# A change to a kernel

A Trainium2 kernel in raw Bass. Each change is traced through the code before it is run; then its result is given, and at the end why.

## The inputs

From the reference program:

~~~python
D_MODEL = 1024
BATCH = 1
SEQ = 256
DEPTH = 1
DEC_BATCH = 1
DEC_SEQ = 2048
PAST_LEN = 128
ATT_HEADS = 8
KV_HEADS = 2
HEAD_DIM = 64
GQA_GROUP = ATT_HEADS // KV_HEADS
ATT_W = ATT_HEADS * HEAD_DIM
WINDOW = 128
BLOCK = 128
N_BUCKETS = 32
MAX_DIST = 128
HY_CH = D_MODEL - ATT_W
SHORT_K = 3
FILTER_HIDDEN = 64
N_BANDS = 16
POS_DIM = 1 + 2 * N_BANDS
FAST_DECAY_PCT = 0.3
SLOW_DECAY_PCT = 1.5
DECAY_TARGET = 1e-2
IN_W = 3 * HY_CH + (ATT_HEADS + 2 * KV_HEADS) * HEAD_DIM
D_FF = -(-8 * D_MODEL // (3 * 256)) * 256
EPS = 1e-6
kernel_name = "hymba_style_hyena_window_gqa_encoder"
_drawn_inputs = setup_inputs
def setup_inputs(seed: int = 0) -> dict:
    key = jax.random.key(seed)
    ks = jax.random.split(key, 24)
    nrm = lambda k, shape, s: jax.random.normal(k, shape, jnp.float32) * s
    return {
        "x_prompt": nrm(ks[0], (BATCH, SEQ, D_MODEL), 1.0),
        "x_sample": nrm(ks[1], (DEC_BATCH, DEC_SEQ, D_MODEL), 1.0),
        "norm1": 1.0 + nrm(ks[2], (DEPTH, D_MODEL), 0.02),
        "w_in": nrm(ks[3], (DEPTH, D_MODEL, IN_W), D_MODEL ** -0.5),
        "conv_w": nrm(ks[4], (DEPTH, SHORT_K, 3 * HY_CH), SHORT_K ** -0.5),
        "conv_b": nrm(ks[5], (DEPTH, 3 * HY_CH), 0.02),
        "f_w1": nrm(ks[6], (DEPTH, POS_DIM, FILTER_HIDDEN), POS_DIM ** -0.5),
        "f_b1": nrm(ks[7], (DEPTH, FILTER_HIDDEN), 0.02),
        "f_freq": 1.0 + nrm(ks[8], (DEPTH, FILTER_HIDDEN), 0.02),
        "f_w2": nrm(ks[9], (DEPTH, FILTER_HIDDEN, FILTER_HIDDEN), FILTER_HIDDEN ** -0.5),
        "f_b2": nrm(ks[10], (DEPTH, FILTER_HIDDEN), 0.02),
        "f_w3": nrm(ks[11], (DEPTH, FILTER_HIDDEN, 2 * HY_CH), FILTER_HIDDEN ** -0.5),
        "hy_skip": nrm(ks[12], (DEPTH, HY_CH), 1.0),
        "q_gain": 1.0 + nrm(ks[13], (DEPTH, HEAD_DIM), 0.02),
        "k_gain": 1.0 + nrm(ks[14], (DEPTH, HEAD_DIM), 0.02),
        "sink": nrm(ks[15], (DEPTH, ATT_HEADS), 0.5),
        "rel_bias": nrm(ks[16], (N_BUCKETS, ATT_HEADS), 0.5),
        "hy_gain": 1.0 + nrm(ks[17], (DEPTH, HY_CH), 0.02),
        "at_gain": 1.0 + nrm(ks[18], (DEPTH, ATT_W), 0.02),
        "w_out": nrm(ks[19], (DEPTH, D_MODEL, D_MODEL), D_MODEL ** -0.5),
        "norm2": 1.0 + nrm(ks[20], (DEPTH, D_MODEL), 0.02),
        "w_gate_up": nrm(ks[21], (DEPTH, D_MODEL, 2 * D_FF), D_MODEL ** -0.5),
        "w_down": nrm(ks[22], (DEPTH, D_FF, D_MODEL), D_FF ** -0.5),
    }
def setup_inputs(seed=0):
    import zlib
    import numpy as np
    out = dict(_drawn_inputs(seed))
    spreads = {}
    factors = {'conv_b': 3.008,
     'f_b1': 3.137,
     'f_freq': 5.406,
     'f_b2': 2.736,
     'q_gain': 5.386,
     'k_gain': 5.625,
     'sink': 8.0,
     'hy_gain': 5.013,
     'at_gain': 5.449,
     'norm2': 5.226}
    for name, (base, spread) in spreads.items():
        noise = np.random.default_rng([zlib.crc32(name.encode()), seed]).standard_normal(out[name].shape)
        drawn = base * np.exp(spread * noise) if base else spread * noise
        out[name] = __import__('jax').numpy.asarray(drawn.astype(out[name].dtype))
    for name, factor in factors.items():
        out[name] = (out[name] * factor).astype(out[name].dtype)
    return out
~~~

## The kernel

This version passes the check below. Parts that the changes do not touch are left out, as marked.

~~~python
import math
from contextlib import ExitStack
import concourse.bass as bass
from concourse import mybir
P = 128
D = 1024
KT = D // P
LS, LP = 2048, 256
T = LS + LP
NTT = T // P
CH = 384
NCH = T // CH
HY = 512
CT = HY // P
HEADS, KVH, HD = 8, 2, 64
# ... lines 16 to 18 left out
NOCT = P // 8
# ... lines 20 to 34 left out
class Room:
# ... lines 36 to 38 left out
    def sb(self, name, shape, dt=F32):
        return self.ctx.enter_context(self.nc.sbuf_tensor(f"{self.tag}_{name}", shape, dt))
    def ps(self, name, shape):
        return self.ctx.enter_context(self.nc.psum_tensor(f"{self.tag}_{name}", shape, F32))
    def sem(self, name):
        if self.spare:
            return self.spare.pop()
        self.own.append(self.ctx.enter_context(self.nc.semaphore(f"{self.tag}_{name}")))
        return self.own[-1]
    def sems(self, name, n):
        return [self.sem(f"{name}{i}") for i in range(n)]
# ... lines 50 to 61 left out
def triple(pe, out, still, moving, start, stop, goes_on=False):
    pe.matmul(out, still[0], moving[0], start=start, stop=False, skip_group_check=goes_on)
    pe.matmul(out, still[0], moving[1], start=False, stop=False, skip_group_check=goes_on)
    return pe.matmul(out, still[1], moving[0], start=False, stop=stop, skip_group_check=goes_on)
# ... lines 66 to 81 left out
class Place:
    def __init__(self, nc, tag, base):
        self.nc, self.tag, self.end = nc, tag, base
    def sb(self, name, shape, dt=F32):
        size = 4 * math.prod(shape[1:]) if dt != BF16 else 2 * math.prod(shape[1:])
        held = self.nc.alloc_sbuf_tensor_at(f"{self.tag}_{name}", shape, dt, offset=self.end)
        self.end += (size + 31) // 32 * 32
        return held
def front(nc, ctx, early, x, w_in, norm1, conv, gains, block_ones, ident_in, z, f_w1, f_w2, f_w3, f_cols, skip, decay, fwd, inv, p_fwd, p_inv, dft16,
# ... lines 91 to 94 left out
    HT = T // 2
# ... lines 96 to 158 left out
    def course(now, norm_rows, weights, turn, u_turn, first_half, second_half, evict):
# ... lines 160 to 170 left out
        for r in range(ROUNDS):
            end = units_of(r) - 1
# ... lines 173 to 217 left out
    def nothing(*_):
        pass
    r = Room(nc, ctx, "pr")
    pr = Place(nc, "pr", SB0)
# ... lines 222 to 228 left out
    gbc_at = pr.end
# ... lines 230 to 236 left out
    cx_at = pr.end
    cx = pr.sb("cx", [P, 2, 2, CH + 2])
    ust_at = pr.end
    ust = pr.sb("ust", [P, 2, 3, P])
    g16 = pr.sb("g16", [P, 3, 2, P], F32R)
    fi = Place(nc, "fi", pr.end)
# ... lines 243 to 262 left out
    fs = Place(nc, "fs", pr.end)
    sa = fs.sb("a", [P, 2, 4, HY])
    sahi = fs.sb("ahi", [P, 2, 4, HY], F32R)
    salo = fs.sb("alo", [P, 2, 4, HY], F32R)
    sout = fs.sb("out", [P, 2, 2, HY])
    ur = Place(nc, "ur", fs.end)
# ... lines 269 to 271 left out
    uhi = ur.sb("uhi", [P, 2, HY], F32R)
    ulo = ur.sb("ulo", [P, 2, HY], F32R)
    ptable = ur.sb("ptable", [P, 2, 2, 2 * LP], F32R)
    qe = Place(nc, "pr", ur.end)
# ... lines 276 to 284 stand in the diff
    pb = hs.sb("pb", [P, 2, HY])
    crossed = hs.sb("crossed", [P, 2, HY])
    g4 = Place(nc, "sp", g4_at).sb("g4", [P, 3, 2, P], F32R)
    qp = Place(nc, "pr", hs.end)
# ... lines 289 to 291 left out
    he = Place(nc, "sp", fs.end)
    yhi = he.sb("yhi", [P, 2, 2, HY], F32R)
    yf = Place(nc, "sp", he.end).sb("yf", [P, 2, 2, HY])
# ... lines 295 to 297 left out
    ir = Place(nc, "ir", pr.end)
# ... lines 299 to 302 left out
    rows_at = ir.end
    rows = ir.sb("rows", [P, 2, HY])
    bias = ir.sb("bias", [P, HEADS, CH])
    bias_end = ir.end
    kept_on = Place(nc, "am", qp.end)
    early_q = kept_on.sb("q", [P, HEADS, P])
    early_k = kept_on.sb("kk", [P, 2, 2, 2, T // 3], F32R)
    br = Place(nc, "br", qe.end - 4 * 2 * 2 * CH - 16928)
# ... lines 311 to 315 left out
    kvst = [Place(nc, "pr", at).sb(name, [P, 2, CH], F32R) for name, at in (("kvst_a", ust_at), ("kvst_b", gbc_at))]
    t_in, t_summed, t_out = r.sems("t_in", 2), r.sem("t_summed"), r.sems("t_out", 2)
    TP, TB = 28, 3
    blocks = Place(nc, "tw", 221408).sb("blocks", [P, TB, 4, P])
# ... lines 320 to 325 left out
    gen = held.ps("gen", [P, 4, 512])
    gbc_in, ident_here, consts = r.sem("gbc_in"), r.sem("ident_here"), r.sem("consts")
    set_up, warm, gain_ready, edge_high, edge_low = r.sem("set_up"), r.sem("warm"), r.sem("gain_ready"), r.sem("edge_high"), r.sem("edge_low")
    x_in = r.sems("x_in", 5)
# ... lines 330 to 332 left out
    raw_in, w_high, w_low = r.sems("raw_in", 2), r.sem("w_high"), r.sem("w_low")
    unit_done, hyena_out, other_out = r.sem("unit_done"), r.sem("hyena_out"), r.sem("other_out")
    centred, tapped, gated = r.sem("centred"), r.sem("tapped"), r.sem("gated")
    u_turned, u_copied, u_stored = r.sem("u_turned"), r.sem("u_copied"), r.sems("u_stored", 2)
    x0_out, q_out, v_turned = [r.sems("x0_out_a", 2), r.sems("x0_out_b", 2)], r.sems("q_out", 2), r.sems("v_turned", 1)[0]
# ... lines 338 to 340 left out
    hidden, phased, wrapped, waved = f.sem("hidden"), f.sem("phased"), f.sems("wrapped", 2), f.sem("waved")
# ... lines 342 to 345 left out
    dec_in, table_in = f.sems("dec_in", 2), f.dma_sems("table_in", 2)
    spectral, copied_a, copied_v = f.sem("spectral"), f.sem("copied_a"), f.sem("copied_v")
    stored = f.dma_sems("stored", 2)
    g_in, a_in, a_high, a_low = f.dma_sem("g_in"), f.sems("a_in", 4), f.sem("a_high"), f.sem("a_low")
    eighths, out_a, out_v, k_stored = f.sem("eighths"), f.sem("out_a"), f.sem("out_v"), f.dma_sems("k_stored", 2)
    y = Room(nc, ctx, "hy")
# ... lines 352 to 358 stand in the diff
    z_in, z_high, z_low, itab_in = y.sems("z_in", 2), y.sem("z_high"), y.sem("z_low"), y.dma_sems("itab_in", 2)
    inverse_done, rows_copied = y.sem("inverse_done"), y.sem("rows_copied")
    k_high, k_low, v_high, v_low = (y.sem(n) for n in ("k_high", "k_low", "v_high", "v_low"))
    kv_stored = y.dma_sems("kv_stored", 2)
    masked, hot_in, row_sum, row_copied, row_out, fallen_in, flipped, bias_out = (
        y.sem(n) for n in ("masked", "hot_in", "row_sum", "row_copied", "row_out", "fallen_in", "flipped", "bias_out"))
    handed_on, q_first, k_first = y.sem("handed_on"), y.sem("q_first"), y.dma_sem("k_first")
    free_again = f.own + [*us_in, u_high, u_low, u_spectral, uo_re, uo_im, *ha_in, *hk_in, ha_high, ha_low, h_spectral, y_summed, y_high,
# ... lines 367 to 373 left out
    mlp = gen[0:64, 0:3, 0:CH]
    NJ = NOCT + 2
    def whole(w):
        return w % 2 == 1 and w < 2 * N2
    def thirds(tile64):
# ... lines 379 to 384 stand in the diff
        return 16 + 64 * (o // 2) if o % 2 == 0 else 64 * (o // 2 + 1)
    def half_of(tile64, half):
        return tile64[:, HT * half:HT * half + HT]
    def side(now, wave, wave_mid, wave_end, made_step, weigh_step, prompt, first_eighth, eighth,
# ... lines 389 to 428 left out
        for t in range(NOCT):
# ... lines 430 to 462 left out
    def sync(sp, opening):
# ... lines 464 to 486 left out
        def constants():
            for dst, src in ((cw[:], conv), (gq[:], gains), (ones[:], block_ones)):
                sp.dma_start(dst, src).then_inc(consts, 16)
            for dst, src in ((zt[:], z), (w1[:], f_w1), (w2[:], f_w2), (cols[:], f_cols), (w3in[0:64, 0], f_w3[:, 0:HY]),
                             (w3in[0:64, 1], f_w3[:, HY:2 * HY]), (w3in[64:128, 1], f_w3[:, HY:2 * HY])):
                sp.dma_start(dst, src).then_inc(f_consts, 16)
# ... lines 493 to 584 left out
        def eighth(t, c):
            if 2 * t + c + 4 < 2 * NOCT:
# ... lines 587 to 589 left out
                sp.wait_ge(u_low, t - 1)
            src = u_samples[t] if t < N2 else u_rows[t * P:(t + 1) * P, :]
            sp.dma_start(us[:, t % 2, :], src).then_inc(us_in[t % 2], 16)
        def first_u():
            for s in range(2):
# ... lines 595 to 634 stand in the diff
            sp.dma_start(iz[:, t % 2].rearrange("p q c -> p (q c)"), z_dram[:, 8 * t:8 * t + 8, :]).then_inc(z_in[t % 2], 16)
        def first_z():
            for o in (NJ - 2, NJ - 3):
                sp.wait_ge(zo_stored[o % 2], z_stores(o))
            bring_z(0)
# ... lines 640 to 675 left out
    def gpsimd(pool, opening):
# ... lines 677 to 688 left out
        def evict(rd, i, c):
            if rd < NG:
                sum_blocks(event(rd, i, c) - 2)
            if rd < NG and i % 2:
                n = CH + 2 if split_chunk(rd, c) else CH
                pool.wait_ge(hyena_out, hyena_number(rd, i, c) + 1)
                pool.tensor_tensor(cx[:, 1, c, 0:n], cx[:, 0, c, 0:n], cx[:, 1, c, 0:n], ALU.mult).then_inc(gated, 1)
        def wave(half, layer):
            if half == 0:
                if layer == 0:
# ... lines 699 to 702 left out
                    pool.tensor_scalar(w3[64:128, 0, :], w3in[64:128, 1, :], -1.0, None, ALU.mult).then_inc(w3_sum, 1)
# ... lines 704 to 715 left out
        def store_part(w):
            pool.wait_ge(copied_a, w + 1)
            pool.wait_ge(copied_v, w + 1)
            if w < 2 * N2:
                dst = f_dram[w // 2, :, w % 2 * 2 * HY:(w % 2 + 1) * 2 * HY]
            else:
                dst = kp_dram[w - 2 * N2]
            pool.dma_start(dst, out[:, w % 2].rearrange("p a c -> p (a c)")).then_inc(stored[w % 2], 16)
# ... lines 724 to 737 left out
        def store_k(t):
            pool.wait_ge(out_a, t + 1)
            pool.wait_ge(out_v, t + 1)
            pool.dma_start(k_dram[t], sout[:, t % 2].rearrange("p a c -> p (a c)")).then_inc(k_stored[t % 2], 16)
# ... lines 742 to 752 left out
        def first_u():
            store_k(NOCT - 1)
        def store_u(t):
            pool.wait_ge(uo_re, t + 1)
            pool.wait_ge(uo_im, t + 1)
            pool.dma_start(a_dram[t], uo[:, t % 2].rearrange("p q c -> p (q c)")).then_inc(uo_stored[t % 2], 16)
        def u_step(t):
# ... lines 760 to 763 left out
            if t == 0:
                pool.wait_ge(eighths, 2 * NOCT)
# ... lines 766 to 768 left out
            if t == 4:
                pool.wait_ge(g_in, 16 * 3)
                for way in range(2):
                    for a, b in ((0, 0), (0, 1), (1, 0), (1, 1)):
                        m = 0 if a == b else (1, 2)[(a + way) % 2]
                        rows64 = slice(64 * a, 64 * a + 64)
                        to = g16[rows64, way, :, 64 * b:64 * b + 64].rearrange("p s (k c) -> p s k c", c=4)
                        pool.tensor_copy(to, g4[rows64, m].bitcast(F32).rearrange("p s (k c) -> p s k c", c=8)[:, :, :, 0:4]).then_inc(g_stacked, 1)
        def product_step(j):
            if j == 0:
                for d in range(2):
                    pool.wait_ge(uo_stored[d], 8 * N2)
# ... lines 781 to 786 stand in the diff
                for c in range(2):
                    pool.tensor_tensor(yf[:, j % 2, c, :], pa[:, c, :], pb[:, c, :], ALU.add).then_inc(y_summed, 1)
                return
# ... lines 790 to 796 stand in the diff
            if o == 0:
                pool.dma_start(y_rows[LS:T].rearrange("(q p) c -> p q c", p=P), zo[:, 0]).then_inc(zo_stored[0], 16)
                return
            for c in range(2):
                for d in range(2):
                    pool.dma_start(quads(z_dram[o - 1], c)[:, :, HY * d:HY * d + HY], zo[64 * d:64 * d + 64, o % 2, c]).then_inc(zo_stored[o % 2], 16)
        def bring_itab(t):
            pool.dma_start(itab[:, t % 2].rearrange("p a b c -> p (a b c)"), inv[t]).then_inc(itab_in[t % 2], 16)
        def first_z():
            store_z(NJ - 2)
# ... lines 807 to 828 left out
        pool.dma_start(g16[:], dft16).then_inc(g_in, 16)
# ... lines 830 to 833 left out
    def tensor(pe, opening):
# ... lines 835 to 844 left out
        def idle_turns(n):
            zeros = out[:, 0, 0, :].bitcast(BF16)
            for _ in range(n):
                pe.matmul(gen[:, 3, 0:CH], zeros[:, 0:P], zeros[:, P:P + CH], start=True, stop=True)
# ... lines 849 to 941 left out
        def transform(w):
# ... lines 943 to 946 left out
            for c in range(2):
# ... lines 948 to 950 left out
                triple(pe, gen[:, 2 + c, :], (table[:, t % 2, 0, o], table[:, t % 2, 1, o]),
                       (hhi[:, t % 2, w % 2], hlo[:, t % 2, w % 2]), True, True).then_inc(spectral, 1)
        def made_step(t):
            if 2 <= t < N2 + 2:
                transform(2 * (t - 2))
            if t < NTT:
# ... lines 957 to 962 left out
                for d in range(2):
                    last = triple(pe, gen[:, d, :], (fhi[:, t % 2], flo[:, t % 2]), (w3hi[:, d], w3lo[:, d]), True, True)
# ... lines 965 to 968 left out
        def prompt(k):
            pe.wait_ge(h_low, NTT)
            for c in range(2):
                pe.wait_ge((copied_a, copied_v)[c], 2 * N2 + k)
                for n in range(2):
                    pe.wait_ge(table_in[n], 16 * (N2 // 2) + 32 * (k + 1))
                    o = slice(c * P, (c + 1) * P)
                    last = triple(pe, gen[:, 2 + c, :], (table[:, n, 0, o], table[:, n, 1, o]), (hhi[:, n, c], hlo[:, n, c]), n == 0, n == 1)
                last.then_inc(spectral, 1)
        def eighth(t, c):
# ... lines 979 to 985 left out
            for n, (m, q) in enumerate((((0, 0), (2, 1)), ((1, 2), (0, 3)))[c]):
                last = triple(pe, gen[:, 2 * (t % 2) + c, :], (g16[:, m, 0], g16[:, m, 1]), (sahi[:, t % 2, q], salo[:, t % 2, q]), n == 0, n == 1)
            last.then_inc(eighths, 1)
        def u_step(t):
            if t < 2:
                pe.wait_ge(out_a, NOCT - 1 + t)
                pe.wait_ge(out_v, NOCT - 1 + t)
            pe.wait_ge(ut_in[t % 2], 16 * (t // 2) + 16)
            pe.wait_ge(u_low, t + 1)
            for c in range(2):
# ... lines 996 to 998 left out
                triple(pe, gen[:, 2 * (t % 2) + c, :], (ut[:, t % 2, 0, o], ut[:, t % 2, 1, o]), (uhi[:, t % 2], ulo[:, t % 2]), True, True).then_inc(u_spectral, 1)
        def product_step(j):
# ... lines 1001 to 1004 left out
                pe.wait_ge(uo_im, N2)
            if j >= 2:
                pe.wait_ge(ha_low, j - 1)
                pe.wait_ge(product, products(j))
# ... lines 1009 to 1015 stand in the diff
                    pe.wait_ge(product, 2 * j - 1 + c)
                for n in range(2):
                    o = slice(c * LP + j * P, c * LP + (j + 1) * P)
                    last = triple(pe, gen[:, c, :], (ptable[:, n, 0, o], ptable[:, n, 1, o]), (uhi[:, n], ulo[:, n]), n == 0, n == 1)
                last.then_inc(h_spectral, 1)
        def return_step(j):
# ... lines 1022 to 1026 left out
            for c in range(2):
                if j >= 2:
                    pe.wait_ge(z_copied, 2 * (j - 2) + c + 1)
                if j < 2:
                    for n in range(2):
                        o = slice(c * P, (c + 1) * P)
                        last = triple(pe, gen[:, 2 + c, :], (pinv[:, j, n, 0, o], pinv[:, j, n, 1, o]), (yhi[:, j % 2, n], ylo[:, j % 2, n]),
                                      j + n == 0, j + n == 2)
                else:
                    last = triple(pe, gen[:, 2 + c, :], (g16[:, 1, 0], g16[:, 1, 1]), (yhi[:, j % 2, c], ylo[:, j % 2, c]), True, True)
                last.then_inc(returned, 1)
        def z_step(t):
            if t < 2:
                pe.wait_ge(product, products(NJ))
                pe.wait_ge(z_copied, 2 * (NJ - 1))
# ... lines 1042 to 1045 left out
            for c in range(2):
                last = triple(pe, gen[:, t % 2, :], (itab[:, t % 2, 0, c], itab[:, t % 2, 1, c]), (zhi[:, t % 2, c, :], zlo[:, t % 2, c, :]), c == 0, c == 1)
            last.then_inc(inverse_done, 1)
            if t == 2:
                pe.wait_ge(hot_in, 32)
                pe.matmul(gen[0:HEADS, 2, :], brow[:], hot[:], start=True, stop=True).then_inc(row_sum, 1)
            if 6 <= t < 6 + HEADS:
                turn_bias(t - 6)
        def turn_bias(n):
# ... lines 1055 to 1059 left out
            pe.matmul(gen[:, 2 + n % 2, 0:CH], fl[:], fallen[:, n, :], start=True, stop=True).then_inc(flipped, 1)
# ... lines 1061 to 1067 left out
    def scalar(act, opening):
# ... lines 1069 to 1077 left out
        def weights(n):
# ... lines 1079 to 1081 left out
            act.copy(whi[:, n % 2], raw[:, n % 2]).then_inc(w_high, 1)
        def turn(rd, j):
            q = turn_number(rd, j)
            if rd and j < 2:
                act.wait_ge(unit_done, 2 * first_unit(rd) - 1)
                if j == 0 and rd != NG:
                    act.copy(xhi[:, :, 0:1], xhi[:, :, GT * P:GT * P + 1].bitcast(F32)).then_inc(edge_high, 1)
# ... lines 1089 to 1093 left out
            elif j < GT:
                for h in range(2):
                    act.wait_ge(x_turned, 2 * q + h + 1)
                    act.copy(xs[:, n % 5, 512 * h:512 * h + 512], turned[:, h, :]).then_inc(x_copied, 1)
            for h in range(2):
# ... lines 1099 to 1104 left out
                if j == GT:
                    act.copy(xhi[:, 4 * h:4 * h + 4, GT * P + 1:GT * P + 2], got[:, :, 0:1]).then_inc(x_high, 1)
                else:
                    act.copy(xhi[:, 4 * h:4 * h + 4, place(rd, j):place(rd, j) + P], got).then_inc(x_high, 1)
        def u_turn(e):
            was = v_event(e - 3)
            if was is not None:
# ... lines 1112 to 1114 left out
                act.copy(v_part(kvst[c], 0), turned[:, c, 0:CH].rearrange("p (j g c) -> p j g c", j=3, g=2)).then_inc(v_high, 1)
# ... lines 1116 to 1121 left out
            act.copy(ust[:, m % 2], turned[:, m % 2, 0:CH].rearrange("p (j c) -> p j c", j=3)).then_inc(u_copied, 1)
# ... lines 1123 to 1127 left out
        def evict(rd, i, c):
# ... lines 1129 to 1148 left out
            if j == 0:
                for s in range(2):
                    act.wait_ge(k_stored[s], 8 * NOCT)
                act.wait_ge(eighths, 2 * NOCT)
            if i == 7:
                sums_out(act)
                dst = vc[:, c, :]
                if rd > NG:
                    act.wait_ge(v_turned, 2 * (rd - NG) - 1 + c)
            else:
                dst = qc[:, m % 3, :]
# ... lines 1160 to 1164 left out
            if i < 7:
# ... lines 1166 to 1168 left out
                act.activation(sq[:, m % 2, :], dst, ACT.Square).then_inc(squared, 1)
            if 10 * (rd - NG) < m <= 10 * (rd - NG + 1):
                root(m - 1)
            if i == 7:
# ... lines 1173 to 1181 left out
                act.copy(kvst[c][:, 0, :], oc[:, c, :]).then_inc(k_high, 1)
        def wave(half, layer):
            if half == 0 and layer == 0:
                act.wait_ge(w3_sum, 4)
                act.copy(w3hi[:], w3[:]).then_inc(w3_high, 1)
        def wave_end(half, layer):
# ... lines 1188 to 1198 left out
            act.copy(feat[64:128, t, 0:1], feat[0:64, t, 0:1]).then_inc(feat_first, 1)
# ... lines 1200 to 1202 left out
        def feature_high(t):
            if t >= 2:
                act.wait_ge(made, t - 1)
            act.copy(fhi[:, t % 2, :], feat[:, t, :]).then_inc(f_high, 1)
        def part_out(w):
# ... lines 1208 to 1210 left out
            act.copy(out[:, w % 2, 0, :], gen[:, 2, :]).then_inc(copied_a, 1)
            if whole(w):
                act.wait_ge(spectral, 2 * w + 2)
                act.copy(out[:, w % 2, 1, :], gen[:, 3, :]).then_inc(copied_v, 1)
        def made_step(t):
            if t:
# ... lines 1217 to 1219 left out
                act.copy(hhi[:, (t - 1) % 2], h[:]).then_inc(h_high, 1)
# ... lines 1221 to 1229 left out
        def eighth_high(n):
# ... lines 1231 to 1234 left out
            act.copy(sahi[:, n // 2 % 2, o], sa[:, n // 2 % 2, o]).then_inc(a_high, 1)
# ... lines 1236 to 1238 left out
        def eighth(t, c):
            if t + 1 < NOCT:
# ... lines 1241 to 1246 left out
            act.copy(sout[:, t % 2, 0, :], gen[:, 2 * (t % 2), :]).then_inc(out_a, 1)
        def u_part(t):
# ... lines 1249 to 1251 left out
            act.copy(uhi[:, t % 2], us[:, t % 2]).then_inc(u_high, 1)
        def first_u():
            u_part(0)
        def u_step(t):
            u_part(t + 1)
            act.wait_ge(u_spectral, 2 * t + 1)
            if t >= 2:
                act.wait_ge(uo_stored[t % 2], 16 * (t // 2))
            act.copy(uo[:, t % 2, 0, :], gen[:, 2 * (t % 2), :]).then_inc(uo_re, 1)
            if t == N2 - 1:
                u_part(t + 2)
        def octet_high(t):
# ... lines 1264 to 1270 stand in the diff
                for s in range(2):
                    act.wait_ge(uo_stored[s], 8 * N2)
            if j >= 2:
# ... lines 1274 to 1289 stand in the diff
            if j >= 1:
                o = j - 1
                for c in range(2):
                    act.wait_ge(returned, 2 * j + c + 1)
                    if o >= 2:
                        act.wait_ge(zo_stored[o % 2], z_stores(o - 2))
                    act.copy(zo[:, o % 2, c, :], gen[:, 2 + c, :]).then_inc(z_copied, 1)
        def z_part(t):
# ... lines 1298 to 1300 left out
            act.copy(zhi[:, t % 2], iz[:, t % 2]).then_inc(z_high, 1)
        def z_parts():
            z_part(0)
        def z_step(t):
# ... lines 1305 to 1309 left out
            act.copy(rows[:, t % 2, :], gen[:, t % 2, :]).then_inc(rows_copied, 1)
# ... lines 1311 to 1317 left out
    def vector(dve, opening):
        def norm(n):
# ... lines 1320 to 1324 left out
            dve.scalar_tensor_tensor(xs[:, n % 5, :], xs[:, n % 5, :], stat[:, n % 2, 2:3], gbc[:], ALU.mult, ALU.mult).then_inc(scaled, 1)
# ... lines 1326 to 1349 left out
        def finish(m):
# ... lines 1351 to 1359 left out
            dve.scalar_tensor_tensor(oc[:, m % 2, :], qc[:, m % 3, :], gain, rt[:, m % 2, :], ALU.mult, ALU.mult).then_inc(normed, 1)
        def evict(rd, i, c):
            if is_hyena(rd, i):
# ... lines 1363 to 1367 left out
                dve.scalar_tensor_tensor(to, acc[:, c, 0:n], w[:, 0:1], to, ALU.mult, ALU.add).then_inc(tapped, 1)
                dve.wait_ge(tapped, j + 1)
                dve.scalar_tensor_tensor(to, acc[:, c, 2:2 + n], w[:, 2:3], to, ALU.mult, ALU.add).then_inc(hyena_out, 1)
# ... lines 1371 to 1381 left out
        def wave(half, layer):
            if half == 0 and layer == 0:
                dve.wait_ge(consts, 16 * 3)
                dve.tensor_scalar(gq[:, 0:1], gq[:, 0:1], HD ** -0.5, None, ALU.mult).then_inc(gain_ready, 1)
# ... lines 1386 to 1390 left out
            dve.tensor_scalar(thirds(a), mlp, cols[:, 2 * layer:2 * layer + 1], cols[:, 1:2], ALU.add, ALU.mult).then_inc(phased, 1)
            dve.wait_ge(phased, n + 1)
            dve.tensor_scalar(w, a, 0.15915494309189535, ROUNDER, ALU.mult, ALU.add).then_inc(wrapped[half], 1)
            dve.wait_ge(wrapped[half], 4 * layer + 1)
            dve.tensor_scalar(w, w, -ROUNDER, None, ALU.add).then_inc(wrapped[half], 1)
        def wave_mid(half, layer):
# ... lines 1397 to 1401 left out
            dve.scalar_tensor_tensor(a, w, -TWO_PI_HI, a, ALU.mult, ALU.add).then_inc(wrapped[half], 1)
            dve.wait_ge(wrapped[half], 4 * layer + 3)
            dve.scalar_tensor_tensor(a, w, -TWO_PI_LO, a, ALU.mult, ALU.add).then_inc(wrapped[half], 1)
# ... lines 1405 to 1410 left out
        def part_out(w):
# ... lines 1412 to 1416 left out
            dve.tensor_copy(out[:, w % 2, 1, :], gen[:, 3, :]).then_inc(copied_v, 1)
# ... lines 1418 to 1422 left out
        def weigh_step(t):
# ... lines 1424 to 1426 left out
            if t < NTT:
# ... lines 1428 to 1431 left out
                dve.tensor_tensor(h[:, 0, :], gen[:, 0, :], dec[:, t % 2, :], ALU.mult).then_inc(weighed, 1)
# ... lines 1433 to 1436 left out
                dve.tensor_tensor(h[:, 1, :], gen[:, 1, :], dec[:, t % 2, :], ALU.mult).then_inc(weighted, 1)
# ... lines 1438 to 1448 left out
        def eighth(t, c):
            if t + 1 < NOCT:
# ... lines 1451 to 1456 left out
            dve.tensor_copy(sout[:, t % 2, 1, :], gen[:, 2 * (t % 2) + 1, :]).then_inc(out_v, 1)
# ... lines 1458 to 1462 left out
        def u_step(t):
            u_part(t + 1)
            dve.wait_ge(u_spectral, 2 * t + 2)
            if t >= 2:
                dve.wait_ge(uo_stored[t % 2], 16 * (t // 2))
            dve.tensor_copy(uo[:, t % 2, 1, :], gen[:, 2 * (t % 2) + 1, :]).then_inc(uo_im, 1)
            if t == N2 - 1:
# ... lines 1470 to 1505 stand in the diff
        def z_part(t):
            dve.wait_ge(z_high, t + 1)
            dve.tensor_tensor(zlo[:, t % 2], iz[:, t % 2], zhi[:, t % 2].bitcast(F32), ALU.subtract).then_inc(z_low, 1)
        def z_parts():
# ... lines 1510 to 1512 left out
        def z_step(t):
            if t + 1 < N2:
                z_part(t + 1)
            if t == 2:
                dve.wait_ge(row_sum, 1)
                dve.tensor_copy(rel[:], gen[0:HEADS, 2, :]).then_inc(row_copied, 1)
            if 6 <= t < 6 + HEADS:
                dve.wait_ge(flipped, t - 5)
                dve.tensor_copy(bias[:, t - 6, :], gen[:, 2 + t % 2, 0:CH]).then_inc(bias_out, 1)
# ... lines 1522 to 1576 left out
def mixers(nc, ctx, middle, spare, carried, steps, sink, w_hy, w_at, hy_gain, at_gain, qk_dram, k2_dram, v2_dram, y_rows, x0_dram, x, h_dram, norm2, xt_dram, used_up):
# ... lines 1578 to 1583 left out
        return P if n in (0, NS) else 0
# ... lines 1585 to 1587 left out
        return sum(units(m) for m in range(n))
# ... lines 1589 to 1617 left out
    z1.end = 82304
# ... lines 1619 to 1651 left out
    consts, gains_in, set_up, w_in, w_high, w_low = r.sem("consts"), r.sem("gains_in"), r.sem("set_up"), r.sems("w_in", 2), r.sem("w_high"), r.sem("w_low")
    k_in, v_in, q_in, q_high, q_low = r.sems("k_in", 2), r.sems("v_in", 3), r.sem("q_in"), r.sem("q_high"), r.sem("q_low")
# ... lines 1654 to 1657 left out
    y_in, x0_in, y_turned, gated = r.sems("y_in", 2), r.sems("x0_in", 2), r.sem("y_turned"), r.sem("gated")
    yh_high, yh_low, ya_high, ya_low = (r.sem(n) for n in ("yh_high", "yh_low", "ya_high", "ya_low"))
    squared, gathered, summed, rooted, recips = (r.sem(n) for n in ("squared", "gathered", "summed", "rooted", "recips"))
    powers, rooted2, recips2, scaled2, x_turned, x_kept, x_out = (*(r.sem(n) for n in ("powers", "rooted2", "recips2", "scaled2", "x_turned", "x_kept")), r.sems("x_out", 2))
    handed_on, paired_up = r.sem("handed_on"), r.sem("paired_up")
    h_in, mixed, added, stored = r.sems("h_in", 2), r.sem("mixed"), r.sem("added"), r.dma_sems("stored", 2)
# ... lines 1664 to 1759 left out
    def gpsimd(pool):
        def bring_k(c):
            if c == 2:
                pool.wait_ge(scored, 8 * 7)
            o = slice(c * T // 3, (c + 1) * T // 3)
            for d in range(2):
                pool.dma_start(kk[64 * d:64 * d + 64, c % 2].rearrange("p b g c -> p (b g) c"), k_parts[:, :, o]).then_inc(k_in[c - 1], 16)
# ... lines 1767 to 1777 left out
        def scale(n):
            pool.wait_ge(rd_copied, n + 1)
            pool.wait_ge(outed, 2 * n + 2)
            pool.tensor_tensor(ao[:, n % 2], ao[:, n % 2], rdt[:], ALU.mult).then_inc(scaled, 1)
# ... lines 1782 to 1807 left out
        def scale_row(t):
# ... lines 1809 to 1811 left out
            pool.tensor_scalar(xs[:], hx[:, t % 2, :], scale2[:, t % 2, 2:3], None, ALU.mult).then_inc(scaled2, 1)
# ... lines 1813 to 1856 left out
    def tensor(pe):
# ... lines 1858 to 1864 left out
        def score_head(n, h):
# ... lines 1866 to 1878 left out
            while at < k0 + nk:
                c, end = at // 6, min(k0 + nk, at // 6 * 6 + 6)
# ... lines 1881 to 2113 left out
    def vector(dve):
# ... lines 2115 to 2150 left out
        def gate(t):
# ... lines 2152 to 2156 left out
            dve.tensor_tensor(yp[:], turn[:, banks[("y", t)], :].rearrange("p (k c) -> p k c", k=CT), x0[:, t % 2], ALU.mult).then_inc(gated, 1)
# ... lines 2158 to 2162 left out
        def add(t, a):
# ... lines 2164 to 2168 left out
            dve.scalar_tensor_tensor(hx[:, t % 2, o], mix[:, a % 2, :], norms[:, t % 2, 2 + m:3 + m], hx[:, t % 2, o], ALU.mult, ALU.add).then_inc(added, 1)
# ... lines 2170 to 2172 left out
        def keep(t, q):
# ... lines 2174 to 2178 left out
            dve.tensor_tensor(xt[:, t % 2, 4 * q:4 * q + 4, :], turn[:, banks[("x", t, q)], :].rearrange("p (k c) -> p k c", k=4),
                              gain2[:, 4 * q:4 * q + 4, :].to_broadcast([P, 4, P]), ALU.mult).then_inc(x_kept, 1)
        def weight_low(k):
            dve.wait_ge(w_high, k + 1)
            dve.scalar_tensor_tensor(wlo[:, k, :], weight_rows(k), gain[:, k:k + 1], whi[:, k, :].bitcast(F32), ALU.mult, ALU.subtract).then_inc(w_low, 1)
        def opening(part):
            if part == 0:
# ... lines 2186 to 2190 left out
                dve.tensor_scalar(nsk[:], sk[:], -1.0, None, ALU.mult).then_inc(set_up, 1)
# ... lines 2192 to 2261 left out
def swiglu(nc, ctx, spare, done, xt_dram, xsum_dram, dsum_dram, h_dram, w_gate_up, w_down, y):
# ... lines 2263 to 2266 left out
    HT = WT // 2
# ... lines 2268 to 2277 left out
    EARLY, FIRST_LATE = 7, 1
# ... lines 2279 to 2289 left out
    DR, AR = 3, 2
# ... lines 2291 to 2311 left out
    ahi = [at(f"ahi{i}", [P, HT], (130720, 68224)[i], F32R) for i in range(AR)]
    alo = [at(f"alo{i}", [P, HT], (132256, 227520)[i], F32R) for i in range(AR)]
# ... lines 2314 to 2326 left out
    w_in, w_summed, w_high, w_low = r.sems("w_in", 2), r.sem("w_summed"), r.sem("w_high"), r.sem("w_low")
    x_in, x_summed, x_summed_too, x_high, x_low = r.sems("x_in", 7), r.sem("x_summed"), r.sem("x_summed_too"), r.sem("x_high"), r.sem("x_low")
    piece_in, piece_summed, piece_out = r.dma_sem("piece_in"), r.sem("piece_summed"), r.dma_sem("piece_out")
    late_in, late_summed, late_out = r.sem("late_in"), r.sem("late_summed"), r.sem("late_out")
    d_in, d_high, d_low = r.sems("d_in", DR), r.sem("d_high"), r.sem("d_low")
    a_summed, a_high, a_low = r.sem("a_summed"), r.sem("a_high"), r.sem("a_low")
    lowered, added, h_in = r.sem("lowered"), r.sem("added"), r.sems("h_in", 4)
# ... lines 2334 to 2366 left out
    def sync(sp):
# ... lines 2368 to 2425 left out
        def store_late(q, odd):
# ... lines 2427 to 2431 left out
            for i in range(2):
                dst = dsum_dram[2 * i:2 * i + 2, :, EARLY + n // 4, o:o + P]
                sp.dma_start(dst.rearrange("x p c -> p x c"), late[i][:]).then_inc(late_out, 16)
        def bring_d(q, k):
            if q < 0 or q >= NQ:
                return
            n = step_of(q, k)
            if n == 0:
                sp.wait_ge(mixed, 4 * NTT)
            if n == 1:
                sp.wait_ge(row_scaled, NTT)
                for s in range(2):
                    sp.wait_ge(h_out[s], 8 * NTT)
            if EARLY <= q < NC and k in SUM_DOWN:
                sp.wait_ge(late_out, 32 * 4 * (q - EARLY + 1))
            if n >= DR:
                sp.wait_ge(lowered, n - DR + 1)
            f = 2 * (q % NC)
            if k in RAW_DOWN:
                row, half = RAW_DOWN[k]
                src = w_down[:, f + row, 512 * half:512 * half + 512]
            else:
                src = dsum_dram[SUM_DOWN[k], :, q % NC, :]
            sp.dma_start(din[d_slot(n)][:], src).then_inc(d_in[n % DR], 16)
# ... lines 2456 to 2488 left out
        def main(close):
            for w in (A11, S3, A22, A12):
                bring_w(1, w)
            for q in range(NQ):
# ... lines 2493 to 2502 left out
                bring_d(q - 1, 3)
                bring_d(q - 1, 4)
# ... lines 2505 to 2507 left out
                bring_d(q - 1, 5)
# ... lines 2509 to 2515 left out
                if q == 0:
                    bring_d(q, 0)
# ... lines 2518 to 2523 left out
                bring_d(q - 1, 6)
# ... lines 2525 to 2528 left out
                if q:
                    bring_d(q, 0)
# ... lines 2531 to 2537 left out
                if q:
                    bring_d(q, 1)
# ... lines 2540 to 2545 left out
                store_piece(q, 1)
                store_late(q, 1)
                if turned(q):
                    store(g - 1, C21)
# ... lines 2550 to 2558 stand in the diff
                store(NG - 1, c)
            sp.wait_ge(stored, 16 * NT * 4 * NG)
        return (ahead_weights, ahead_rows), main
    def gpsimd(pool):
# ... lines 2563 to 2605 left out
        def temper(q, c):
# ... lines 2607 to 2609 left out
            pool.tensor_tensor(block, block, silu[c][:], ALU.mult).then_inc(tempered, 1)
# ... lines 2611 to 2627 left out
        def last_low(k):
# ... lines 2629 to 2631 left out
            pool.tensor_tensor(alo[n % AR][:], acts[:, STILL[k]], ahi[n % AR][:].bitcast(F32), ALU.subtract).then_inc(a_low, 1)
# ... lines 2633 to 2661 left out
    def tensor(pe):
        def product(s, at):
# ... lines 2664 to 2736 left out
    def scalar(act):
        def keep(s, n):
# ... lines 2739 to 2741 left out
            act.copy(kept[n][:], bank(X)).then_inc(copied, 1)
# ... lines 2743 to 2751 left out
        def weight_high(s, part):
# ... lines 2753 to 2755 left out
            if part == 0:
# ... lines 2757 to 2759 left out
                act.copy(whi[p][:, 0:3], wraw[p][:, 0:3]).then_inc(w_high, 1)
            else:
                act.wait_ge(w_summed, 4 * s + 4)
                act.copy(whi[p][:, 3:7], wraw[p][:, 3:7]).then_inc(w_high, 1)
        def down_high(q, k):
# ... lines 2765 to 2768 left out
            act.copy(dhi[d_slot(n)][:], din[d_slot(n)][:]).then_inc(d_high, 1)
# ... lines 2770 to 2777 left out
            act.copy(ahi[n % AR][:], acts[:, STILL[k]]).then_inc(a_high, 1)
        def row_high(g, x):
# ... lines 2780 to 2785 left out
            act.copy(xhi[x][:], xraw[x][:]).then_inc(x_high, 1)
# ... lines 2787 to 2844 left out
    def vector(dve):
# ... lines 2846 to 2857 left out
        def corner_straight(q):
# ... lines 2859 to 2863 left out
            dve.tensor_tensor(acts[:, HELD[C21]], silu[C21][:], bank(X), ALU.mult).then_inc(straight, 1)
# ... lines 2865 to 2871 left out
        def down_low(q, k):
# ... lines 2873 to 2880 left out
            dve.tensor_tensor(alo[n % AR][:], acts[:, STILL[k]], ahi[n % AR][:].bitcast(F32), ALU.subtract).then_inc(a_low, 1)
# ... lines 2882 to 3007 left out
def build(nc, given, y):
# ... lines 3009 to 3012 left out
    f_dram, k_dram = scratch(nc, "f_dram", (N2, P, 4 * HY)), scratch(nc, "k_dram", (NOCT, P, 2 * HY))
    kp_dram, row_dram = scratch(nc, "kp_dram", (2, P, 2 * HY)), scratch(nc, "row_dram", (HEADS, 512))
    a_dram, z_dram = scratch(nc, "a_dram", (N2, P, 2 * HY)), scratch(nc, "z_dram", (NOCT, P, 2 * HY))
# ... lines 3016 to 3136 left out
~~~

## The check

Each version is built for the chip and then run in the instruction-level simulator with its race detector on. The run must end, and the outputs must be finite and agree with the reference within bounds. A version can fail by a data race, a semaphore race, a deadlock, NaN or inf, wrong values, a read of memory that it has not written, or a refusal by the build. The simulator fills memory that was never written with NaN and refuses most reads of bytes that still belong to an earlier tile.

## Change 1, to the kernel above

~~~diff
--- before.py
+++ after.py
@@ -276,9 +276,9 @@
     oc = qe.sb("oc", [P, 2, CH])
     vc = qe.sb("vc", [P, 2, CH])
     hs = Place(nc, "sp", pr.end)
-    ha = hs.sb("a", [P, 2, 2, HY])
-    alo = Place(nc, "sp", hs.end - 4 * 2 * 2 * HY).sb("alo", [P, 2, 2, HY], F32R)
-    hk = hs.sb("k", [P, 2, 2, 2, HY])
+    ha = hs.sb("a", [P, 3, 2, HY])
+    alo = Place(nc, "sp", hs.end - 4 * 3 * 2 * HY).sb("alo", [P, 3, 2, HY], F32R)
+    hk = hs.sb("k", [P, 3, 2, HY])
     ahi = hs.sb("ahi", [P, 2, 2, HY], F32R)
     g4_at = hs.end
     pa = hs.sb("pa", [P, 2, HY])
@@ -352,7 +352,7 @@
     us_in, ut_in, ptable_in, pinv_in = y.sems("us_in", 2), y.dma_sems("ut_in", 2), y.dma_sem("ptable_in"), y.dma_sem("pinv_in")
     u_high, u_low, u_spectral, uo_re, uo_im = (y.sem(n) for n in ("u_high", "u_low", "u_spectral", "uo_re", "uo_im"))
     uo_stored, zo_stored, rows_stored = y.dma_sems("uo_stored", 2), y.dma_sems("zo_stored", 2), y.dma_sems("rows_stored", 2)
-    ha_in, hk_in, ha_high, ha_low = y.sems("ha_in", 2), y.sems("hk_in", 2), y.sem("ha_high"), y.sem("ha_low")
+    ha_in, hk_in, ha_high, ha_low = y.sems("ha_in", 2), y.sems("hk_in", 3), y.sem("ha_high"), y.sem("ha_low")
     h_spectral, product, y_summed, y_high, y_low = (y.sem(n) for n in ("h_spectral", "product", "y_summed", "y_high", "y_low"))
     returned, z_copied = y.sem("returned"), y.sem("z_copied")
     g_stacked, swapped = y.sem("g_stacked"), y.sem("swapped")
@@ -379,6 +379,14 @@
         return tile64.rearrange("p (a c) -> p a c", a=3)
     def quads(rows8, c):
         return rows8.rearrange("(n h k) x -> h n k x", h=2, k=4)[c]
+    def spectrum(j, imaginary=0):
+        return j if j < 2 else 2 * j - 2 + imaginary
+    def spectrum_in(u):
+        return sum(16 if v < 2 else 64 for v in range(u % 3, u + 1, 3))
+    def spectrum_used(u):
+        if u < 2:
+            return products(u + 1)
+        return products((u + 1) // 2 + 1) if u % 2 else products((u + 2) // 2) + 2
     def products(j):
         return 2 * min(j, 2) + 3 * max(j - 2, 0)
     def z_stores(o):
@@ -595,40 +603,45 @@
                 sp.wait_ge(u_stored[s], 16 * NU // 2)
             bring_u(0)
             bring_u(1)
-        def bring_k(j):
-            if j >= 2:
-                sp.wait_ge(product, products(j - 1))
-            if j < 2:
-                sp.dma_start(hk[:, j, 0].rearrange("p q c -> p (q c)"), kp_dram[j]).then_inc(hk_in[j], 16)
-                return
+        def bring_k(u):
+            if u >= 3:
+                sp.wait_ge(product, spectrum_used(u - 3))
+            if u < 2:
+                sp.dma_start(hk[:, u].rearrange("p q c -> p (q c)"), kp_dram[u]).then_inc(hk_in[u], 16)
+                return
+            t, o = (u - 2) // 2, HY * (u % 2)
             for c in range(2):
                 for d in range(2):
-                    sp.dma_start(hk[64 * d:64 * d + 64, j % 2, c].rearrange("p q c -> p (q c)"), quads(k_dram[j - 2], c)).then_inc(hk_in[j % 2], 16)
+                    sp.dma_start(hk[64 * d:64 * d + 64, u % 3, c], quads(k_dram[t], c)[:, :, o:o + HY]).then_inc(hk_in[u % 3], 16)
         def bring_octet(t):
             if t == 0:
                 for s in range(2):
                     sp.wait_ge(uo_stored[s], 8 * N2)
-            if t >= 2:
-                sp.wait_ge(h_spectral, 2 * t + 2)
+            if t >= 3:
+                sp.wait_ge(h_spectral, 2 * t)
             for c in range(2):
                 for d in range(2):
-                    sp.dma_start(ha[64 * d:64 * d + 64, t % 2, c], a_dram[:, 8 * t + 4 * c:8 * t + 4 * c + 4, HY * d:HY * d + HY]).then_inc(ha_in[t % 2], 16)
+                    sp.dma_start(ha[64 * d:64 * d + 64, t % 3, c], a_dram[:, 8 * t + 4 * c:8 * t + 4 * c + 4, HY * d:HY * d + HY]).then_inc(ha_in[t % 2], 16)
         def u_step(t):
             bring_u(t + 2)
             if t == N2 - 2:
                 for s in range(2):
                     sp.wait_ge(k_stored[s], 8 * NOCT)
-                bring_k(0)
-                bring_k(1)
+                for u in range(3):
+                    bring_k(u)
         def product_step(j):
             if j == 0:
-                bring_octet(0)
-                bring_octet(1)
-            elif 2 <= j < NOCT:
-                bring_octet(j)
+                for t in range(3):
+                    bring_octet(t)
+                return
+            if 2 <= j < NJ - 1:
+                bring_k(spectrum(j + 1))
+            if 2 <= j < NOCT - 1:
+                bring_octet(j + 1)
+            if j < NJ - 1:
+                bring_k(spectrum(j + 1, 1))
         def return_step(j):
-            if -1 <= j < NJ - 3:
-                bring_k(j + 3)
+            pass
         def bring_z(t):
             if t >= 2:
                 sp.wait_ge(z_low, t - 1)
@@ -781,6 +794,8 @@
             if j == 1:
                 pool.wait_ge(h_spectral, 4)
                 pool.dma_start(pinv[:], p_inv).then_inc(pinv_in, 16)
+            if j >= 4:
+                store_z(j - 4)
             pool.wait_ge(product, products(j + 1))
             if j >= 2:
                 pool.wait_ge(returned, 2 * j - 2)
@@ -790,7 +805,7 @@
             pool.tensor_tensor(yf[:, j, 0, :], pa[:, 0, :], pb[:, 1, :], ALU.subtract).then_inc(y_summed, 1)
             pool.tensor_tensor(yf[:, j, 1, :], pa[:, 1, :], pb[:, 0, :], ALU.add).then_inc(y_summed, 1)
         def return_step(j):
-            if j >= 2:
+            if j >= NJ - 2:
                 store_z(j - 2)
         def store_z(o):
             pool.wait_ge(z_copied, 2 * o + 2)
@@ -1009,7 +1024,7 @@
                 if j == 2:
                     pe.wait_ge(g_stacked, 8)
                 for c in range(2):
-                    triple(pe, gen[:, c, :], (g16[:, 0, 0], g16[:, 0, 1]), (ahi[:, j % 2, c], alo[:, j % 2, c]), True, True).then_inc(h_spectral, 1)
+                    triple(pe, gen[:, c, :], (g16[:, 0, 0], g16[:, 0, 1]), (ahi[:, j % 2, c], alo[:, (j - 2) % 3, c]), True, True).then_inc(h_spectral, 1)
                 return
             for c in range(2):
                 if j:
@@ -1264,7 +1279,7 @@
             act.wait_ge(ha_in[t % 2], 64 * (t // 2) + 64)
             if t >= 2:
                 act.wait_ge(h_spectral, 2 * t + 2)
-            act.copy(ahi[:, t % 2], ha[:, t % 2]).then_inc(ha_high, 1)
+            act.copy(ahi[:, t % 2], ha[:, t % 3]).then_inc(ha_high, 1)
         def y_part(j):
             act.wait_ge(y_summed, 2 * j + 2)
             if j == 0:
@@ -1274,16 +1289,16 @@
                 act.wait_ge(returned, 2 * j - 2)
             act.copy(yhi[:, j % 2], yf[:, j % 2]).then_inc(y_high, 1)
         def product_step(j):
-            if j:
-                y_part(j - 1)
             if j >= 2:
                 for c in range(2):
                     act.wait_ge(h_spectral, 2 * j + 1 + c)
                     act.wait_ge(product, products(j) + c)
                     act.activation(crossed[0:64, c], gen[64:128, c, :], ACT.Copy, scale=-1.0).then_inc(swapped, 1)
                     act.copy(crossed[64:128, c], gen[0:64, c, :]).then_inc(swapped, 1)
-            if 1 <= j < NJ - 1:
-                octet_high(j - 1)
+            if j < NOCT:
+                octet_high(j)
+            if j:
+                y_part(j - 1)
         def return_step(j):
             if j == NJ - 2:
                 y_part(NJ - 1)
@@ -1470,36 +1485,35 @@
                 u_part(t + 2)
         def octet_low(t):
             dve.wait_ge(ha_high, t + 1)
-            dve.tensor_tensor(alo[:, t % 2], ha[:, t % 2], ahi[:, t % 2].bitcast(F32), ALU.subtract).then_inc(ha_low, 1)
+            dve.tensor_tensor(alo[:, t % 3], ha[:, t % 3], ahi[:, t % 2].bitcast(F32), ALU.subtract).then_inc(ha_low, 1)
         def y_part(j):
             dve.wait_ge(y_high, j + 1)
             dve.tensor_tensor(ylo[:, j % 2], yf[:, j % 2], yhi[:, j % 2].bitcast(F32), ALU.subtract).then_inc(y_low, 1)
         def product_step(j):
+            dve.wait_ge(hk_in[spectrum(j) % 3], spectrum_in(spectrum(j)))
+            if j:
+                dve.wait_ge(y_summed, 2 * j)
             if j < 2:
-                if j:
-                    y_part(j - 1)
-                    octet_low(j - 1)
-                    dve.wait_ge(y_summed, 2 * j)
                 if j == 0:
                     dve.wait_ge(g_stacked, 8)
-                dve.wait_ge(hk_in[j % 2], 16)
                 for c, dst in enumerate((pa, pb)):
                     dve.wait_ge(h_spectral, 2 * j + c + 1)
                     by = gen[:, c:c + 1, :].to_broadcast([P, 2, HY])
-                    dve.tensor_tensor(dst[:], hk[:, j, 0], by, ALU.mult).then_inc(product, 1)
-                return
-            dve.wait_ge(hk_in[j % 2], 64 * (j // 2) + 16)
-            dve.wait_ge(y_summed, 2 * j)
-            dve.wait_ge(h_spectral, 2 * j + 2)
-            for c in (1, 0):
-                if c == 0:
-                    dve.wait_ge(swapped, 4 * j - 6)
-                dve.tensor_tensor(pa[:, c], hk[:, j % 2, c, 0], gen[:, c, :], ALU.mult).then_inc(product, 1)
-            y_part(j - 1)
-            dve.wait_ge(swapped, 4 * j - 4)
-            dve.tensor_tensor(pb[:], hk[:, j % 2, :, 1], crossed[:], ALU.mult).then_inc(product, 1)
-            if j < NJ - 1:
-                octet_low(j - 1)
+                    dve.tensor_tensor(dst[:], hk[:, j], by, ALU.mult).then_inc(product, 1)
+            else:
+                u, v = spectrum(j), spectrum(j, 1)
+                dve.wait_ge(h_spectral, 2 * j + 2)
+                for c in (1, 0):
+                    if c == 0:
+                        dve.wait_ge(swapped, 4 * j - 6)
+                    dve.tensor_tensor(pa[:, c], hk[:, u % 3, c], gen[:, c, :], ALU.mult).then_inc(product, 1)
+                dve.wait_ge(swapped, 4 * j - 4)
+                dve.wait_ge(hk_in[v % 3], spectrum_in(v))
+                dve.tensor_tensor(pb[:], hk[:, v % 3], crossed[:], ALU.mult).then_inc(product, 1)
+            if j < NOCT:
+                octet_low(j)
+            if j:
+                y_part(j - 1)
         def return_step(j):
             if j == NJ - 2:
                 y_part(NJ - 1)
@@ -2550,9 +2564,10 @@
                 if q == 0:
                     close(1)
                     bring_d(q, 1)
+                bring_d(q, 2)
+                if q == 0:
                     for c in (C11, C12, C22, C21):
                         bring_h(0, c)
-                bring_d(q, 2)
             for k in range(3, NK):
                 bring_d(NQ - 1, k)
             for c in STORES:
~~~

### Trace

1. The hunks, in order.
- Layout: `ha` and `alo` become [P, 3, 2, HY], `hk` becomes [P, 3, 2, HY], and `alo` is still laid over `ha`.
- Semaphores: `hk_in` goes from 2 to 3. `ha_in` stays at 2.
- Helpers: `spectrum`, `spectrum_in` and `spectrum_used` are new.
- Sync: `bring_k` works by half spectrum, `bring_octet` by `t % 3`, three octets are issued at step 0, and `return_step` is empty.
- Pool: `store_z` moves into `product_step` for j >= 4, and `return_step` keeps the tail.
- PE: `alo` is read at `(j - 2) % 3`.
- Scalar: `ha[:, t % 3]`, `octet_high(j)` one step earlier, `y_part` last.
- Vector: `alo` and `ha` by `t % 3`, `hk` by `u % 3`, `octet_low(j)` one step earlier.
- swiglu sync: `bring_d(q, 2)` goes before `bring_h`.

2. Layout. HY = 512, fp32. Old: `ha` 2·2·512·4 = 8192, `hk` 2·2·2·512·4 = 16384, sum 24576. New: `ha` 12288 and `hk` 12288, sum 24576. `ahi`, `g4_at`, `pa` and everything behind keep their addresses. `alo` at `hs.end - 4 * 3 * 2 * HY` = `hs.end` - 12288 lies exactly on `ha`. No space question remains.

3. Are the `hk` slots safe? `u` = 0, 1 are the prompt spectra. For j >= 2, `spectrum(j)` = 2j-2 and its partner is 2j-1.
- u = 3 (sync step 1) waits for `spectrum_used(0)` = products(1) = 2, which is both step 0 products.
- u = 4 (step 2) waits for `spectrum_used(1)` = products(2) = 4, step 1 done.
- u = 5 (step 2) waits for `spectrum_used(2)` = products(2)+2 = 6, the two `pa` products of step 2, the only readers of u = 2.
- u = 6 (step 3) waits for `spectrum_used(3)` = products(3) = 7, the `pb` product.

In general step j brings 2j after products(j) and 2j+1 after products(j)+2, so the reader is always finished. The counts are `spectrum_in(2)` = 64, `spectrum_in(3)` = 16+64 = 80 and `spectrum_in(4)` = 80, and `hk_in[u % 3]` has one transfer group in flight because the slot wait precedes each refill. The last is u = 2(NJ-1)-1, brought at j = NJ-2. These hold.

4. Are the `ha` slots safe as memory? Octet t is read by PE at step t+2, after which `h_spectral` is 2(t+2)+2 = 2t+6. `bring_octet(t)` refills the slot of t-3, read at step t-1, count 2t. The line `sp.wait_ge(h_spectral, 2 * t)` for t >= 3 matches. The in-place `alo` write by `octet_low(t-3)` precedes that matmul through `ha_low`. The bytes themselves are protected.

5. Is `ha_in` still sound? Sync step 0 now runs `for t in range(3): bring_octet(t)`. Octets 0, 1 and 2 are issued in a row, with no wait between them except the `uo_stored` one at t == 0, since `if t >= 3` guards the other. Each octet is four DMAs with `.then_inc(ha_in[t % 2], 16)`.
- Octet 0 goes to `ha_in[0]`, four times 16.
- Octet 1 goes to `ha_in[1]`.
- Octet 2 goes to `ha_in[0]` again, four times 16, into slot 2.

The scalar consumer of octet 0 runs `act.wait_ge(ha_in[t % 2], 64 * (t // 2) + 64)`, which is `ha_in[0] >= 64`. Eight DMAs worth up to 128 are then in flight on that semaphore. The value 64 can be reached by, say, three DMAs of octet 0 and one of octet 2, or by partial engine increments from all eight. `act.copy(ahi[:, 0], ha[:, 0])` may then read a quarter of `ha` that has not landed.

6. Does any other line order octet 2 behind octet 0's arrival? The old guard, `if t >= 2: sp.wait_ge(h_spectral, 2 * t + 2)`, held octet 2 until octet 0 had been multiplied, so each semaphore carried one octet. That is the removed wait. All eight DMAs come from the same issuing engine, but the Trainium skill's DMA page says completion is not FIFO per issuing engine, and that two DMAs in flight sharing one semaphore let a wait pass before the first has landed; it asks for one semaphore per in-flight slot. Nothing closes this.

7. Does it recur? At sync step j, `bring_octet(j + 1)` waits for `h_spectral` 2j+2. For j = 2 that is octet 3 on `ha_in[1]`, with a wait of 6. By then PE step 2 has run, which needed `ha_low` 1, so only octet 0 is known to be consumed; octet 1 on `ha_in[1]` is waited for by `octet_high(1)` at scalar step 1. Scalar step 2's swaps feed products, not PE step 2, and PE step 2's wait on products(2) = 4 does not by itself cover `octet_high(1)` unless the vector queue passed `octet_low(0)` first. So the later trips are close too, but step 5 already suffices: octets 0 and 2 overlap on every schedule.

8. Deadlock? Vector step j: products, then `octet_low(j)` waits for `ha_high` j+1, from scalar `octet_high(j)`, which needs `h_spectral` 2j+2 (PE step j) and octet j, issued at sync step j-1. Then `y_part(j-1)` waits for scalar `y_part(j-1)`, which needs `y_summed` 2j from pool step j-1. Pool step j needs products(j+1), issued by vector before those waits. PE step j needs `ha_low` j-1 and products(j), both from earlier steps. Sync step j needs only products(j)+2 and `h_spectral` 2j+2. No cycle appears among the printed lines.

9. `ahi[:, t % 2]` is rewritten after `h_spectral` 2t+2, that is, after octet t-2's matmul at step t. The earlier start of `octet_high(0)` touches `ahi` inside the former `sahi`; the PE finished the eighths before the `u_spectral` increments that the scalar engine already waited for. This closes.

10. Pool: `store_z(j - 4)` in `product_step` for j up to NJ-1 covers 0 to NJ-5, and `return_step` from NJ-2 covers NJ-4 onward. `store_z` waits for `z_copied` 2o+2. The interleave of `product_step` and `return_step` is in left-out lines; the old `-1 <= j` bound suits an offset of two, under which the order of stores is kept.

11. swiglu: `bring_d(0, 2)` has n = 2 < DR and so takes no `lowered` wait; it follows `bring_d(0, 1)`, which holds the `row_scaled` and `h_out` waits. `bring_h` merely moves behind it. For q other than 0 nothing alters.

12. Ranking. The one solid fault is `ha_in` kept at two semaphores for three slots: octets 0 and 2 are always outstanding together while the scalar engine waits for 64. A stale read of `ha` is the consequence of the same fault, but the wait that different increments can meet comes first. The forecast is a semaphore race on `ha_in[0]` at `octet_high(0)`.

Verdict before the run: it fails with a semaphore race (chance of passing: 9 in 100).

### Result

The version failed with a semaphore race.

~~~text
SemaphoreRace: SP (I-837) increments semaphore 210:hy_ha_in0 from 64 to 80 and is not ordered after Activation (I-24217)'s wait for it >= 64, which can be met by SP (I-829) (incremented it to 16), SP (I-830) (incremented it to 32), SP (I-831) (incremented it to 48), SP (I-832) (incremented it to 64) and also by SP (I-830) (incremented it to 32), SP (I-831) (incremented it to 48), SP (I-832) (incremented it to 64) and this update: on hardware the wait may pass after either.
~~~

## Trying a fix

Step 5 found it: I-829 to I-832 are octet 0's four DMAs, I-837 belongs to octet 2, and I-24217 is the wait of `octet_high(0)`. A repair must order each octet's increments after its predecessor's on that semaphore; step 7's later pairs need it too.

~~~diff
--- before.py
+++ after.py
@@ -618,4 +618,6 @@
                 for s in range(2):
                     sp.wait_ge(uo_stored[s], 8 * N2)
+            if t >= 2:
+                sp.wait_ge(ha_in[t % 2], 64 * (t // 2))
             if t >= 3:
                 sp.wait_ge(h_spectral, 2 * t)
~~~

Octet t is issued only after `ha_in[t % 2]` reaches 64 * (t // 2), the full count through octet t-2, so no later increment can replace a counted one. Three slots remain, no semaphore is added, and the wait needs only DMAs already issued, so no cycle arises. The remaining risk is a hidden second fault, likely where left-out lines decide: the step interleave, or the earlier `bring_d(q, 2)` in swiglu. Chance of passing: 77 in 100.

The patched version passed the check.

The simulator pass confirms the order that the new `ha_in` wait supplies (the patched version was not run on a chip). "A repair must order each octet's increments" is too strong: one semaphore per slot, as step 6 asks, with the scalar wait's divisor changed to 3, would also do without ordering octet 2 after octet 0. Octet t now waits until t-2 has landed, more order than the three slots need, and the loads of octets t and t-2 no longer overlap. The forecast's doubts on the step interleave and `bring_d(q, 2)` rested on left-out lines.

## Why change 1 failed

The deciding rule, from the Trainium skill's DMA page: completion is not FIFO per issuing engine, so a count below their total, shared by two transfers in flight, does not say which has landed. Before the change, `if t >= 2: sp.wait_ge(h_spectral, 2 * t + 2)` held octet 2 until octet 0 had been multiplied. By that page a chip is exposed too: `act.copy` may read a part of `ha` that has not landed (not run).

The trace in hindsight. Steps 5 and 6 decided it, by the true cause.

Step 7 is false in "does not by itself cover `octet_high(1)` unless the vector queue passed `octet_low(0)` first": product count 4 always follows `octet_low(0)`, which needs only `ha_high` 1, and that does not cover `octet_high(1)`. Step 7's "overlap on every schedule" and step 12's "always outstanding together" are false too: octets 0 and 2 are unordered on every schedule, and overlap is only possible. Step 8's "octet j, issued at sync step j-1" is loose for the first octets: octets 0, 1 and 2 are all issued at step 0, which leaves its deadlock argument intact.

Step 7's doubt about octet 3 against octet 1 on `ha_in[1]` is sound by the printed lines, though some PE lines are left out; the patched version's wait at t = 3 for 64 removes it. Step 10's interleave and step 11's n = 2 rested on left-out lines. The simulator pass settles both for the checker.

To carry over. When a ring of DMA buffers gains a slot and its prefetch guard is loosened, count the transfers that can be in flight on each completion semaphore: where a wait takes less than their total, let either the semaphore index and the wait's divisor follow the new slot count, or each transfer be issued only after the previous one on its semaphore has landed.
